# A change to a kernel

A Trainium2 kernel in Tile for eight cores. Each change is traced through the code before it is run; then its result is given, and at the end why.

## The inputs

From the reference program:

~~~python
D_MODEL = 1024
BATCH = 1
SEQ = 512
DEPTH = 2
CHUNK = 64
N_A_LAYERS = DEPTH // 2
N_B_LAYERS = DEPTH - N_A_LAYERS
MIX_WIDTH = D_MODEL
MEM_TOKENS = 256
MEM_HEADS = 4
MEM_WIDTH = D_MODEL // 4
MEM_HEAD_DIM = MEM_WIDTH // MEM_HEADS
A_WIDTH = MIX_WIDTH - MEM_WIDTH
A_HEADS = 4
A_HEAD_DIM = A_WIDTH // A_HEADS
A_CONV = 4
B_HEAD_DIM = 64
B_HEADS = A_WIDTH // B_HEAD_DIM
B_WIDTH = B_HEADS * B_HEAD_DIM
BAND_CHUNKS = 9
BAND = BAND_CHUNKS * CHUNK
KV_PAD = BAND - CHUNK
MAX_REL = 128
REL_SIZE = MAX_REL + CHUNK
D_FF = ((8 * D_MODEL // 3 + 127) // 128) * 128
FFN_CONV = 3
A_IN = 4 * A_WIDTH + 2 * A_HEADS + MEM_WIDTH
B_IN = B_WIDTH + MEM_WIDTH
EPS = 1e-6
kernel_name = "yoco_mlstm_chunkband_memxattn_convffn"
_drawn_inputs = setup_float32
def setup_float32(seed: int = 0) -> dict:
    key = jax.random.key(0)
    ks = jax.random.split(key, 24)
    f32 = jnp.float32
    def nrm(k, shape, scale):
        return jax.random.normal(k, shape, f32) * scale
    gate_b = jnp.concatenate([
        nrm(ks[5], (N_A_LAYERS, A_HEADS), 0.1),
        jnp.linspace(3.0, 6.0, A_HEADS, dtype=f32)[None, :] + nrm(ks[6], (N_A_LAYERS, A_HEADS), 0.1),
    ], axis=-1)
    return {
        "x": nrm(ks[0], (BATCH, SEQ, D_MODEL), 1.0),
        "mem": nrm(ks[1], (BATCH, MEM_TOKENS, D_MODEL), 1.0),
        "norm_mix_g": 1.0 + nrm(ks[2], (DEPTH, D_MODEL), 0.1),
        "norm_ffn_g": 1.0 + nrm(ks[3], (DEPTH, D_MODEL), 0.1),
        "a_w_in": nrm(ks[4], (N_A_LAYERS, D_MODEL, A_IN), D_MODEL ** -0.5),
        "a_gate_b": gate_b,
        "a_conv_w": nrm(ks[7], (N_A_LAYERS, A_CONV, 2 * A_WIDTH), A_CONV ** -0.5),
        "a_conv_b": nrm(ks[8], (N_A_LAYERS, 2 * A_WIDTH), 0.02),
        "a_head_g": 1.0 + nrm(ks[9], (N_A_LAYERS, A_WIDTH), 0.1),
        "a_w_out": nrm(ks[10], (N_A_LAYERS, MIX_WIDTH, D_MODEL), MIX_WIDTH ** -0.5),
        "kv_norm_g": 1.0 + nrm(ks[11], (D_MODEL,), 0.1),
        "w_kv": nrm(ks[12], (D_MODEL, 2 * B_WIDTH), D_MODEL ** -0.5),
        "b_w_in": nrm(ks[13], (N_B_LAYERS, D_MODEL, B_IN), D_MODEL ** -0.5),
        "b_rel_bias": nrm(ks[14], (N_B_LAYERS, B_HEADS, REL_SIZE), 0.5),
        "b_w_out": nrm(ks[15], (N_B_LAYERS, MIX_WIDTH, D_MODEL), MIX_WIDTH ** -0.5),
        "mem_w_kv": nrm(ks[16], (DEPTH, D_MODEL, 2 * MEM_WIDTH), D_MODEL ** -0.5),
        "ffn_w_up": nrm(ks[17], (DEPTH, D_MODEL, 2 * D_FF), D_MODEL ** -0.5),
        "ffn_conv_w": nrm(ks[18], (DEPTH, FFN_CONV, D_FF), FFN_CONV ** -0.5),
        "ffn_conv_b": nrm(ks[19], (DEPTH, D_FF), 0.02),
        "ffn_w_down": nrm(ks[20], (DEPTH, D_FF, D_MODEL), D_FF ** -0.5),
        "final_g": 1.0 + nrm(ks[21], (D_MODEL,), 0.1),
    }
def setup_float32(seed=0):
    import zlib
    import numpy as np
    out = dict(_drawn_inputs(seed))
    spreads = {}
    factors = {'a_conv_b': 7.497, 'kv_norm_g': 2.909, 'ffn_conv_b': 4.31}
    for name, (base, spread) in spreads.items():
        noise = np.random.default_rng([zlib.crc32(name.encode()), seed]).standard_normal(out[name].shape)
        drawn = base * np.exp(spread * noise) if base else spread * noise
        out[name] = __import__('jax').numpy.asarray(drawn.astype(out[name].dtype))
    for name, factor in factors.items():
        out[name] = (out[name] * factor).astype(out[name].dtype)
    return out
def setup_inputs():
    return {k: jnp.asarray(v).astype(jnp.bfloat16) for k, v in setup_float32(0).items()}
~~~

## The kernel

This version passes the check below.

~~~python
import math
import ml_dtypes
import numpy as np
import concourse.bass as bass
from concourse import mybir
BF = mybir.dt.bfloat16
F32 = mybir.dt.float32
ACT = mybir.ActivationFunctionType
ALU = mybir.AluOpType
AX = mybir.AxisListType
GROUPS = [list(range(8))]
ALL = ("core_a", "core_b", "hbm")
EPS = 1e-6
NEG = -1e30
FT = (128, 128, 96)
FO = (0, 128, 256)
def input_shard_spec():
    return {
        "b_rel_bias": (None, ("core_a", "core_b"), None),
        "ffn_conv_w": (None, None, ALL),
        "ffn_conv_b": (None, ALL),
        "a_head_g": (None, ALL),
    }
def _tables():
    t = np.zeros((128, 6, 128), np.float32)
    s = np.arange(128)
    t[:, 0] = np.eye(128)
    t[:, 1] = np.eye(128)[::-1]
    t[:, 2] = 1.0
    t[:96, 3, :96] = 1.0
    t[:, 4] = np.where(s[:, None] <= s[None, :], 0.0, NEG)
    t[:, 5] = np.where(s[:, None] <= s[None, :], 1.0, 0.0)
    f = np.stack([t[:, 0], t[:, 5]], 1)
    t = t[:, :5].astype(ml_dtypes.bfloat16)
    c = np.zeros((128, 5), np.float32)
    c[:96, 0] = 1.0
    c[96:, 1] = 1.0
    c[:, 2] = EPS
    c[:, 3] = 1.0
    c[:, 4] = math.log(EPS / 2)
    return t, f, c
def kernel(tc, ins, outs):
    nc = tc.nc
    out = outs[0]
    tab_np, tabf_np, col_np = _tables()
    tab_d = nc.inline_tensor(tab_np, name="tab_d")
    tabf_d = nc.inline_tensor(tabf_np, name="tabf_d")
    col_d = nc.inline_tensor(col_np, name="col_d")
    edram = nc.dram_tensor("edram", [2, 640], BF)
    def after(a, b):
        tc.add_manual_dep(a.ins, b.ins.name,
                          mybir.DependencyInfo(mybir.DependencyClass.Sync, mybir.DependencyReason.DATA),
                          reason="load pacing")
    with tc.sbuf_pool(name="sb", bufs=1) as sb, tc.sbuf_pool(name="wk", bufs=2) as wk, \
            tc.psum_pool(name="ps", bufs=7) as psp, \
            tc.psum_pool(name="pw", bufs=1) as pwp, \
            tc.manual_schedule(engines={mybir.EngineType.PE, mybir.EngineType.Activation, mybir.EngineType.DVE}), nc.allow_non_contiguous_dma(reason="weights"):
        early_cm = tc.sbuf_pool(name="early", bufs=1)
        where = [early_cm.__enter__()]
        def st(shape, dt, name, pool=None, **kw):
            return (pool or where[0]).tile(shape, dt, name=name, **kw)
        def bank(name, dt=F32):
            return psp.tile([128, 512 if dt == F32 else 1024], dt, name=name, tag="ps")
        def act(o, i, f, bias=0.0, scale=1.0, **kw):
            return nc.scalar.activation(o, i, f, bias=bias, scale=scale, **kw)
        def mm(o, l, r, start, stop):
            return nc.tensor.matmul(o, l, r, start=start, stop=stop, skip_group_check=True)
        pending = []
        def ld(o, i, gate=None, paced=False):
            d = nc.sync.dma_start(out=o, in_=i)
            if gate is not None:
                after(d, gate)
            if paced:
                if len(pending) >= 2:
                    after(d, pending[-2])
                pending.append(d)
            return d
        stt = nc.vector.scalar_tensor_tensor
        tt = nc.vector.tensor_tensor
        x_in = ins["x"][0]
        xt = [st([128, 1024], BF, f"xt{i}") for i in range(4)]
        consts = st([128, 5, 128], BF, "consts", sb)
        ident, anti, ones, onesE, tri = (consts[:, i] for i in range(5))
        for i in range(4):
            ld(xt[i][:], x_in[i * 128:(i + 1) * 128, :])
        grow = st([6, 1024], BF, "grow")
        nc.scalar.dma_start(out=consts[:, 0], in_=tab_d[:, 0])
        nc.scalar.dma_start(out=grow[0:2], in_=ins["norm_mix_g"][:])
        nc.scalar.dma_start(out=grow[2:4], in_=ins["norm_ffn_g"][:])
        nc.gpsimd.dma_start(grow[4:5], ins["kv_norm_g"][:].rearrange("(o n) -> o n", o=1))
        nc.gpsimd.dma_start(grow[5:6], ins["final_g"][:].rearrange("(o n) -> o n", o=1))
        cols = st([128, 5], F32, "cols", sb)
        nc.gpsimd.dma_start(cols[:], col_d[:])
        ft = st([128, 2, 128], F32, "ft")
        nc.gpsimd.dma_start(ft[:], tabf_d[:])
        identf, trif = ft[:, 0], ft[:, 1]
        nc.gpsimd.dma_start(consts[:, 1:5], tab_d[:, 1:5])
        epsc = st([128, 1], F32, "epsc", sb)[:]
        nc.vector.memset(epsc, EPS)
        zt = st([128, 512], BF, "zt", sb)
        nc.vector.memset(zt[:], 0.0)
        zr = st([128, 512], F32, "zr")
        nc.vector.memset(zr[:], 0.0)
        onesf = st([128, 128], F32, "onesf")
        nc.vector.memset(onesf[:], 1.0)
        onesr = st([1, 512], BF, "onesr")
        nc.vector.memset(onesr[:], 1.0)
        wps = pwp.tile([128, 512], F32, name="wps")
        def warm(n):
            for _ in range(n):
                mm(wps[:], zt[:, 0:128], zt[:], True, True)
        pid = nc.sync.partition_id()
        pr = pid // 2
        half = pid % 2
        aw = ins["a_w_in"][0].rearrange("(k p) n -> p k n", p=128)
        wm = st([128, 8, 64], BF, "wm")
        wgt = st([128, 8, 2], BF, "wgt")
        wq = st([128, 8, 256], BF, "wq")
        wk_ = st([128, 8, 256], BF, "wk_")
        wv = st([128, 8, 96], BF, "wv")
        wo = st([128, 8, 96], BF, "wo")
        crow = st([5, 2, 192], BF, "crow")
        brow = st([1, 2, 192], BF, "brow")
        gb = st([128, 2], BF, "gb")
        ld(wq[:], aw[:, :, bass.ds(pr * 192, 256)])
        for q in range(2):
            ld(crow[0:4, q], ins["a_conv_w"][0, :, bass.ds(q * 768 + pr * 192, 192)])
            ld(brow[:, q], ins["a_conv_b"][:, bass.ds(q * 768 + pr * 192, 192)])
        ld(wgt[:, :, 0:1], aw[:, :, bass.ds(3072 + pr, 1)])
        ld(wgt[:, :, 1:2], aw[:, :, bass.ds(3076 + pr, 1)])
        for q in range(2):
            ld(gb[:, q:q + 1], ins["a_gate_b"][0:1, bass.ds(q * 4 + pr, 1)].to_broadcast([128, 1]))
        ld(wk_[:], aw[:, :, bass.ds(768 + pr * 192, 256)])
        memt = st([128, 2, 1024], BF, "memt")
        ld(memt[:], ins["mem"][0].rearrange("(i p) n -> p i n", p=128))
        wmk = st([128, 8, 128], BF, "wmk")
        wmv = st([128, 8, 64], BF, "wmv")
        for l in range(2):
            mw = ins["mem_w_kv"][l].rearrange("(k p) n -> p k n", p=128)
            ld(wmk[:, :, l * 64:l * 64 + 64], mw[:, :, bass.ds(pr * 64, 64)])
            ld(wmv[:, :, l * 32:l * 32 + 32], mw[:, :, bass.ds(256 + pid * 32, 32)])
        ld(wm[:], aw[:, :, bass.ds(3080 + pr * 64, 64)])
        ld(wv[:], aw[:, :, bass.ds(1536 + pid * 96, 96)])
        ld(wo[:], aw[:, :, bass.ds(2304 + pid * 96, 96)])
        xo = st([64, 1024], BF, "xo")
        ld(xo[:], x_in[bass.ds(pid * 64, 64), :])
        hg = st([96, 1], BF, "hg")
        ld(hg[:], ins["a_head_g"][0].rearrange("(c o) -> c o", o=1))
        etab = st([1, 2, 192], BF, "etab")
        ext = st([1, 2, 640], BF, "ext")
        etf = st([1, 2, 192], F32, "etf")
        ld(etab[:, 0], ins["b_rel_bias"][0, bass.ds(half, 1), :])
        ld(etab[:, 1], ins["b_rel_bias"][0, 2:3, :])
        frow = st([8, 352], BF, "frow")
        ld(frow[0:6], ins["ffn_conv_w"][:].rearrange("l t c -> (l t) c"))
        ld(frow[6:8], ins["ffn_conv_b"][:])
        wup = [None, None]
        wdn = [None, None]
        def load_up(l, gate=None):
            wup[l] = st([128, 8, 704], BF, f"wup{l}", sb if l == 0 else None)
            uw = ins["ffn_w_up"][l].rearrange("(k p) n -> p k n", p=128)
            for a in range(2):
                ld(wup[l][:, a * 4:a * 4 + 4, 352:704], uw[:, a * 4:a * 4 + 4, bass.ds(2816 + pid * 352, 352)],
                   gate, True)
            for a in range(2):
                ld(wup[l][:, a * 4:a * 4 + 4, 0:352], uw[:, a * 4:a * 4 + 4, bass.ds(pid * 352, 352)], gate, True)
        def load_dn(l, j, gate=None):
            if j == 0:
                wdn[l] = [sb.tile([128, 8, 1024], BF, name=f"wdn{l}{q}", tag=f"wdn{q}") for q in range(3)]
            dw = ins["ffn_w_down"][l].rearrange("(r x) n -> x r n", x=352)
            for r0 in (0, 2, 4, 6):
                ld(wdn[l][j][:FT[j], r0:r0 + 2], dw[FO[j]:FO[j] + FT[j], r0:r0 + 2, :], gate, True)
        ts = nc.vector.tensor_scalar
        tset = st([128, 1], F32, "tset", sb)
        act(tset[:], epsc, ACT.Sqrt)
        warm(20)
        hT = st([128, 8, 512], BF, "hT")
        ssx = st([128, 4], F32, "ssx")
        rx = st([128, 4], F32, "rx")
        tp = [bank(f"tp{j}", BF) for j in range(4)]
        def xsum(i):
            junk = wk.tile([128, 1024], BF, name="junk")
            if i != 1:
                act(junk[:], xt[i][:], ACT.Square, scale=1.0 / 32, accum_out=ssx[:, i:i + 1])
            else:
                stt(junk[:], xt[i][:], 1.0 / 1024, xt[i][:], ALU.mult, ALU.mult, accum_out=ssx[:, i:i + 1])
        def xroot(i):
            act(rx[:, i:i + 1], ssx[:, i:i + 1], ACT.Sqrt, bias=epsc)
        def xtr(i):
            nc.vector.reciprocal(rx[:, i:i + 1], rx[:, i:i + 1])
            xs = wk.tile([128, 1024], BF, name="xs")
            nc.vector.tensor_scalar_mul(xs[:], xt[i][:], rx[:, i:i + 1])
            for k in range(8):
                c = (k % 2) * 512 + i * 128
                nc.tensor.transpose(tp[k // 2][:, c:c + 128], xs[:, k * 128:(k + 1) * 128], ident)
        xsum(0)
        xsum(1)
        xroot(0)
        xsum(2)
        xroot(1)
        xtr(0)
        warm(3)
        xsum(3)
        xroot(2)
        xtr(1)
        warm(3)
        gallf = st([128, 8, 6], F32, "gallf", sb)
        pt = bank("pt", BF)
        for k in range(8):
            nc.tensor.transpose(pt[:, k * 6:k * 6 + 6], grow[:, k * 128:(k + 1) * 128], ident[0:6, 0:6])
        nc.vector.tensor_copy(gallf[:], pt[:, 0:48].rearrange("p (k g) -> p k g", k=8))
        xtr(2)
        xroot(3)
        act(tset[:], epsc, ACT.Exp)
        warm(3)
        xtr(3)
        for k in range(8):
            src = tp[k // 2][:, (k % 2) * 512:(k % 2) * 512 + 512]
            if k in (1, 3, 5):
                act(hT[:, k], src, ACT.Identity, scale=gallf[:, k, 0:1])
            else:
                nc.vector.tensor_scalar_mul(hT[:, k], src, gallf[:, k, 0:1])
        def proj(w, c0, c1, name, src, ps=None, p0=0):
            n = c1 - c0
            ps = bank(name) if ps is None else ps
            for k in range(8):
                mm(ps[p0:p0 + n], w[:, k, c0:c1], src(k), k == 0, k == 7)
            return ps
        hsrc = lambda k: hT[:, k, :]
        qk = []
        xcs = []
        wqk2 = st([128, 8, 128], BF, "wqk2")
        nc.gpsimd.tensor_copy(wqk2[:, :, 0:64], wq[:, :, 128:192])
        nc.gpsimd.tensor_copy(wqk2[:, :, 64:128], wk_[:, :, 128:192])
        hgh = st([96, 1], F32, "hgh")
        nc.gpsimd.tensor_scalar_mul(hgh[:], hg[:], 0.5)
        def pq_block(b):
            ps = proj((wq, wk_, wqk2)[b], 0, 128, "pq", hsrc)
            xc = st([128, 512], BF, f"xc{b}")
            nc.scalar.copy(xc[:], ps[:])
            xcs.append(xc)
        def conv_block(b):
            xc = xcs[b]
            py = bank("py")
            for j, s in enumerate((0, 1, 2, 3)):
                mm(py[:, s:], dgw[:, b, 3 - s], xc[:, 0:512 - s], j == 0, False)
            if b < 2:
                mm(py[:], brow[:, b, 0:128], onesr[:], False, True)
            else:
                mm(py[0:64], brow[:, 0, 128:192], onesr[:], False, True)
                mm(py[64:128], brow[:, 1, 128:192], onesr[:], False, True)
            th = wk.tile([128, 512], BF, name="th")
            act(th[:], py[:], ACT.Tanh, scale=0.5)
            if b < 2:
                z = st([128, 512], BF, f"qk{b}")
                stt(z[:], th[:], 1.0, py[:], ALU.add, ALU.mult)
                qk.append(z)
            else:
                for h in range(2):
                    z = st([64, 512], BF, f"qk{b + h}")
                    sl = slice(h * 64, h * 64 + 64)
                    stt(z[:], th[sl], 1.0, py[sl], ALU.add, ALU.mult)
                    qk.append(z)
        pq_block(0)
        pg = bank("pg")
        for i in range(4):
            for k in range(8):
                mm(pg[:, i * 2:i * 2 + 2], hT[:, k, i * 128:(i + 1) * 128], wgt[:, k], k == 0, k == 7)
        gt = st([128, 8, 4], F32, "gt")
        gi, gf, e1, lf, pl, aa = (gt[:, i] for i in range(6))
        pgv = pg[:, 0:8].rearrange("p (i g) -> p g i", g=2)
        tt(gf, pgv[:, 1], gb[:, 1:2].to_broadcast([128, 4]), ALU.add)
        stt(e1, gf, -1.0, gf, ALU.mult, ALU.min)
        act(e1, e1, ACT.Exp)
        act(e1, e1, ACT.Ln, bias=cols[:, 3:4])
        tt(gi, pgv[:, 0], gb[:, 0:1].to_broadcast([128, 4]), ALU.add)
        cwf = st([128, 3, 4], F32, "cwf")
        pt = bank("pt", BF)
        for b, (q, c0, n, p0) in enumerate(((0, 0, 128, 0), (1, 0, 128, 0), (0, 128, 64, 0), (1, 128, 64, 64))):
            bb = min(b, 2)
            nc.tensor.transpose(pt[p0:p0 + n, bb * 4:bb * 4 + 4], crow[0:4, q, c0:c0 + n], ident[0:4, 0:4])
        nc.vector.tensor_copy(cwf[:], pt[:, 0:12].rearrange("p (b t) -> p b t", b=3))
        dgw = st([128, 3, 4, 128], BF, "dgw")
        def build_dg(b):
            for t_ in range(4):
                nc.vector.tensor_scalar_mul(dgw[:, b, t_], ident, cwf[:, b, t_:t_ + 1])
        build_dg(0)
        act(tset[:], epsc, ACT.Tanh)
        stt(lf, gf, 0.0, e1, ALU.min, ALU.subtract)
        nc.vector.memset(pl[:, 0:1], 0.0)
        for i in range(1, 4):
            tt(pl[:, i:i + 1], pl[:, i - 1:i], lf[:, i - 1:i], ALU.add)
        build_dg(1)
        pq_block(1)
        pF = bank("pF")
        nc.tensor.matmul(pF[:, 0:4], trif, lf, start=True, stop=False, skip_group_check=True)
        nc.tensor.matmul(pF[:, 0:4], onesf[:], pl, start=False, stop=True, skip_group_check=True)
        Fc = gt[:, 6]
        nc.vector.tensor_copy(Fc, pF[:, 0:4])
        tt(aa, gi, Fc, ALU.subtract)
        acol = gt[:, 7]
        nc.vector.tensor_scalar_add(acol, aa, math.log(0.25 / math.sqrt(192.0)))
        dga = st([128, 4, 128], F32, "dga")
        dgf = st([128, 4, 128], F32, "dgf")
        for dst, col in ((dga, aa), (dgf, Fc)):
            tt(dst[:], identf.unsqueeze(1).to_broadcast([128, 4, 128]), col.unsqueeze(2).to_broadcast([128, 4, 128]),
               ALU.mult)
        conv_block(0)
        pq_block(2)
        pa = bank("pa")
        pfb = bank("pfb")
        nc.tensor.matmul(pa[:], onesf[:], dga[:].rearrange("p i t -> p (i t)"), start=True, stop=True)
        build_dg(2)
        conv_block(1)
        nc.tensor.matmul(pfb[:], onesf[:], dgf[:].rearrange("p i t -> p (i t)"), start=True, stop=True)
        Mb = st([128, 512], F32, "Mb")
        nc.vector.tensor_tensor_scan(Mb[:], pa[:], zr[:], 0.0, ALU.max, ALU.max)
        nmd = st([128, 4, 128], F32, "nmd")
        tt(nmd[:], tri.unsqueeze(1).to_broadcast([128, 4, 128]), Mb[:].rearrange("p (i t) -> p i t", i=4),
           ALU.subtract)
        em = st([128, 512], F32, "em")
        Dm = [st([128, 512 - 128 * i], BF, f"Dm{i}") for i in range(4)]
        mT = st([128, 8, 256], BF, "mT")
        for i in range(2):
            pt = bank("pt", BF)
            for k in range(8):
                nc.tensor.transpose(pt[:, k * 128:(k + 1) * 128], memt[:, i, k * 128:(k + 1) * 128], ident)
            (nc.vector.tensor_copy if i else nc.scalar.copy)(
                mT[:, :, i * 128:(i + 1) * 128], pt[:].rearrange("p (k t) -> p k t", k=8))
        conv_block(2)
        tt(em[:], pfb[:], Mb[:], ALU.add)
        def dmask(i):
            act(Dm[i][:, 0:128], nmd[:, i], ACT.Exp, bias=acol[:, i:i + 1])
            if i < 3:
                act(Dm[i][:, 128:], Mb[:, 128 * (i + 1):512], ACT.Exp, bias=acol[:, i:i + 1], scale=-1.0)
        dmask(0)
        pk = bank("pk")
        for k in range(8):
            mm(pk[:, 0:256], wmk[:, k], mT[:, k], k == 0, k == 7)
        kmT = st([128, 256], BF, "kmT", sb)
        nc.vector.tensor_copy(kmT[:], pk[:, 0:256])
        pv = bank("pv")
        for i in range(2):
            for k in range(8):
                mm(pv[:, i * 64:i * 64 + 64], mT[:, k, i * 128:(i + 1) * 128], wmv[:, k], k == 0, k == 7)
        vm = st([128, 2, 64], BF, "vm", sb)
        nc.vector.tensor_copy(vm[:], pv[:, 0:128].rearrange("p (i d) -> p i d", i=2))
        ps = bank("pqm")
        proj(wm, 0, 64, "pqm", hsrc, ps)
        qm0 = st([64, 512], BF, "qm0")
        nc.scalar.mul(qm0[:], ps[0:64], 0.125)
        dmask(1)
        evac_turn = [0]
        class Unit:
            def __init__(self, i, nk, score, vsel, po, r0, r1):
                self.a = (i, nk, score, vsel, po, r0, r1)
            def front(self):
                i, nk, score, vsel, po, r0, r1 = self.a
                ps = bank("psc")
                score(ps)
                nmx = wk.tile([128, 1], F32, name="nmx", bufs=6)
                nc.vector.tensor_reduce(nmx[:], ps[:, 0:nk], op=ALU.max, axis=AX.X, negate=True)
                self.p = wk.tile([128, 512], BF, name="prob", bufs=5)
                sm = wk.tile([128, 1], F32, name="sm", bufs=6)
                act(self.p[:, 0:nk], ps[:, 0:nk], ACT.Exp, bias=nmx[:], accum_out=sm[:])
                rc = wk.tile([128, 1], F32, name="rc", bufs=6)
                nc.vector.reciprocal(rc[:], sm[:])
                self.dg = wk.tile([128, 128], BF, name="dg", bufs=5)
                nc.vector.tensor_scalar_mul(self.dg[:], ident, rc[:])
            def back(self):
                i, nk, score, vsel, po, r0, r1 = self.a
                pt = bank("ptp")
                for b in range(nk // 128):
                    mm(pt[:, b * 128:(b + 1) * 128], self.p[:, b * 128:(b + 1) * 128], self.dg[:], True, True)
                self.pT = wk.tile([128, 512], BF, name="pT", bufs=4)
                evac_turn[0] = (evac_turn[0] + 1) % 3
                (nc.scalar.copy if evac_turn[0] else nc.vector.tensor_copy)(self.pT[:, 0:nk], pt[:, 0:nk])
            def pv(self):
                i, nk, score, vsel, po, r0, r1 = self.a
                nb = nk // 128
                for b in range(nb):
                    mm(po[r0:r1, i * 128:(i + 1) * 128], vsel(b), self.pT[:, b * 128:(b + 1) * 128],
                       b == 0, b == nb - 1)
        def mem_units(q, kk, l, po):
            return [Unit(i, 256, (lambda ps, i=i: mm(ps[:, 0:256], q[:, i * 128:(i + 1) * 128], kk, True, True)),
                         (lambda b: vm[:, b, l * 32:l * 32 + 32]), po, 96, 128) for i in range(4)]
        mix = st([128, 2, 512], BF, "mix", sb)
        pmo = bank("pmo")
        mu = mem_units(qm0, kmT[0:64], 0, pmo)
        pnum = bank("pnum")
        pden = bank("pden")
        sds = []
        def s_block(i):
            n = 512 - 128 * i
            sl = slice(i * 128, (i + 1) * 128)
            ps = bank("pS")
            mm(ps[:, 0:n], qk[1][:, sl], qk[0][:, i * 128:], True, False)
            mm(ps[:, 0:n], qk[3][:, sl], qk[2][:, i * 128:], False, True)
            sd = wk.tile([128, 512], BF, name="sd", bufs=4)
            tt(sd[:, 0:n], ps[:, 0:n], Dm[i][:], ALU.mult)
            sds.append(sd)
        def n_block(i):
            n = 512 - 128 * i
            mm(pden[:, i * 128:], ones, sds[i][:, 0:n], i == 0, i == 3)
            mm(pnum[0:96, i * 128:], vt[:, i], sds[i][:, 0:n], i == 0, i == 3)
        vt = st([128, 4, 96], BF, "vt")
        og = st([96, 512], BF, "og")
        ogg = st([96, 512], BF, "ogg")
        dmx = st([128, 512], F32, "dmx")
        sqn = st([96, 512], BF, "sqn")
        def vproj():
            pvt = bank("pvt")
            for i in range(4):
                for k in range(8):
                    mm(pvt[:, i * 96:i * 96 + 96], hT[:, k, i * 128:(i + 1) * 128], wv[:, k], k == 0, k == 7)
            nc.scalar.copy(vt[:], pvt[:, 0:384].rearrange("p (i d) -> p i d", i=4))
        def oproj():
            po_ = proj(wo, 0, 96, "po", hsrc)
            act(og[:], po_[0:96], ACT.Tanh, scale=0.5)
            ts(ogg[:], og[:], 1.0, hgh[:], ALU.add, ALU.mult)
        def head_out(a):
            c = slice(a * 256, a * 256 + 256)
            act(sqn[:, c], pnum[0:96, c], ACT.Square)
            act(dmx[:, c], pden[:, c], ACT.Square, scale=math.sqrt(EPS / 2))
            stt(dmx[:, c], dmx[:, c], 1e-36, em[:, c], ALU.max, ALU.max)
            tt(mix[0:96, 0, c], pnum[0:96, c], ogg[:, c], ALU.mult)
        def head_v(a, pss):
            c = slice(a * 256, a * 256 + 256)
            mm(pss[:, c], onesE[0:96], sqn[:, c], True, True)
            stt(mix[:, 1, c], pss[:, c], 1.0 / 192, dmx[:, c], ALU.mult, ALU.add)
        mu[0].front()
        s_block(0)
        mu[1].front()
        dmask(2)
        dmask(3)
        act(em[:], em[:], ACT.Exp, bias=cols[:, 4:5], scale=-2.0)
        s_block(1)
        vproj()
        mu[0].back()
        mu[2].front()
        s_block(2)
        oproj()
        n_block(0)
        mu[1].back()
        mu[3].front()
        s_block(3)
        mu[0].pv()
        n_block(1)
        mu[2].back()
        mu[1].pv()
        n_block(2)
        n_block(3)
        mu[3].back()
        head_out(0)
        pss = bank("pss")
        mu[2].pv()
        head_v(0, pss)
        mu[3].pv()
        head_out(1)
        act(tset[:], epsc, ACT.Sqrt)
        head_v(1, pss)
        nc.scalar.copy(mix[96:128, 0], pmo[96:128])
        xT = st([128, 8, 64], F32, "xT", sb)
        pt = bank("pt", BF)
        for k in range(8):
            nc.tensor.transpose(pt[:, k * 64:(k + 1) * 64], xo[:, k * 128:(k + 1) * 128], ident[0:64, 0:64])
        fpar = st([128, 3, 8], F32, "fpar", sb)
        ptf = bank("ptf", BF)
        for j in range(3):
            nc.tensor.transpose(ptf[0:FT[j], j * 8:j * 8 + 8], frow[:, FO[j]:FO[j] + FT[j]], ident[0:8, 0:8])
        nc.vector.tensor_copy(xT[:], pt[:, 0:512].rearrange("p (k t) -> p k t", k=8))
        for j in range(3):
            nc.vector.tensor_copy(fpar[0:FT[j], j], ptf[0:FT[j], j * 8:j * 8 + 8])
        warm(10)
        nc.vector.memset(ext[:], 0.0)
        nc.vector.tensor_copy(etf[:], etab[:])
        for h in range(2):
            nc.vector.tensor_scalar_add(ext[:, h, 0:383], ext[:, h, 0:383], etf[:, h, 191:192])
            nc.vector.tensor_copy(ext[:, h, 383:575], etab[:, h, ::-1])
            nc.vector.tensor_scalar_add(ext[:, h, 575:640], ext[:, h, 575:640], etf[:, h, 0:1])
        wout0 = st([128, 8, 1024], BF, "wout0", sb, tag="wout")
        ow = ins["a_w_out"][0]
        for r0 in (0, 4):
            ld(wout0[0:96, r0:r0 + 4], ow[r0 * 96:r0 * 96 + 384, :].rearrange("(r p) n -> p r n", p=96), None, True)
        ld(wout0[96:128], ow[768:1024, :].rearrange("(r p) n -> p r n", p=32), None, True)
        load_up(0)
        load_dn(0, 0)
        load_dn(0, 1)
        load_dn(0, 2)
        early_cm.__exit__(None, None, None)
        late_cm = tc.sbuf_pool(name="late", bufs=1, reuse_waits="tile")
        where[0] = late_cm.__enter__()
        mixr = st([128, 8, 2, 64], BF, "mixr", sb)
        with tc.collective(replica_groups=GROUPS, shared_outs=[mixr[:]], sems=1) as cc:
            (s,) = cc.sems
            n = cc.remote_dma_broadcast_einops(mixr[:], mix[:], remote_sem=s, rearrange="R p a (S t) -> S p R a t")
            cc.wait_inc(s, n, acquire=[mixr[:]])
        v2 = st([128, 4, 64], F32, "v2")
        mv = mixr[:].rearrange("p (q h) a t -> p q h a t", h=2)
        tt(v2[:], mv[:, :, 0, 1], mv[:, :, 1, 1], ALU.add)
        rm = st([128, 4, 64], F32, "rm")
        mixn = st([128, 4, 2, 64], BF, "mixn")
        for p in range(2):
            act(rm[:, 2 * p:2 * p + 2], v2[:, 2 * p:2 * p + 2], ACT.Sqrt, bias=cols[:, 1:2], scale=cols[:, 0:1])
        for p in range(2):
            nc.vector.reciprocal(rm[:, 2 * p:2 * p + 2], rm[:, 2 * p:2 * p + 2])
            for h in range(2):
                tt(mixn[:, 2 * p:2 * p + 2, h], mv[:, 2 * p:2 * p + 2, h, 0], rm[:, 2 * p:2 * p + 2], ALU.mult)
        mixf = mixn[:].rearrange("p q h t -> p (q h) t")
        def norm(xin, gi_, name, wm_=8):
            ps = bank("pn")
            xg = []
            for a in range(2):
                sq = wk.tile([128, 4, 64], BF, name="sqx")
                act(sq[:], xin[a], ACT.Square, scale=1.0 / 32)
                for k in range(4):
                    mm(ps[:, 0:64], ones, sq[:, k], a == 0 and k == 0, a == 1 and k == 3)
                if gi_ is None:
                    xg.append(xin[a])
                else:
                    t = wk.tile([128, 4, 64], F32, name="xg")
                    tt(t[:], xin[a], gallf[:, a * 4:a * 4 + 4, gi_:gi_ + 1].to_broadcast([128, 4, 64]), ALU.mult)
                    xg.append(t[:])
            warm(wm_)
            r = wk.tile([128, 64], F32, name="rn")
            act(r[:], ps[:, 0:64], ACT.Sqrt, bias=epsc)
            act(tset[:], epsc, ACT.Tanh)
            nc.vector.reciprocal(r[:], r[:])
            res = []
            for a in range(2):
                h = st([128, 4, 64], BF, f"{name}{a}")
                tt(h[:], xg[a], r[:].unsqueeze(1).to_broadcast([128, 4, 64]), ALU.mult)
                res.append(h)
            return res
        def allgather(h, name):
            res = [st([128, 4, 512], BF, f"{name}{a}", tag=f"ag{a}", bufs=2) for a in range(2)]
            with tc.collective(replica_groups=GROUPS, shared_outs=[g[:] for g in res], sems=2) as cc:
                incs = [cc.remote_dma_broadcast_einops(res[a][:], h[a][:], remote_sem=cc.sems[a],
                                                       repeat="R p k t -> S p k (R t)") for a in range(2)]
                for a in range(2):
                    cc.wait_inc(cc.sems[a], incs[a], acquire=[res[a][:]])
            return lambda k: res[k // 4][:, k % 4, :]
        def addres(ps, xin, name):
            o = st([128, 4, 64], F32, name)
            tt(o[:], ps[:, 0:256].rearrange("p (k t) -> p k t", k=4), xin, ALU.add)
            return o[:]
        def outproj(w, m, xin, name):
            pd = [bank("pout") for _ in range(2)]
            for a, rs in ((0, range(4)), (1, range(4)), (0, range(4, 8)), (1, range(4, 8))):
                for r in rs:
                    for c in range(4):
                        mm(pd[a][:, c * 64:c * 64 + 64], w[:, r, (a * 4 + c) * 128:(a * 4 + c + 1) * 128], m(r),
                           r == 0 and c == 0, r == 7)
            return [addres(pd[a], xin[a], f"{name}{a}") for a in range(2)]
        def ffn(l, xin, gi_, name, in_window, after_send):
            h = norm(xin, gi_, f"h{name}")
            src = allgather(h, f"ag{name}")
            w = wup[l]
            pgs = [None] * 3
            pus = [None] * 3
            gate = []
            def up(dst, j, off, ks):
                if dst[j] is None:
                    dst[j] = bank("pup")
                for k in ks:
                    m_ = mm(dst[j][0:FT[j]], w[:, k, off + FO[j]:off + FO[j] + FT[j]], src(k), k == 0, k == 7)
                return m_
            lo, hi = range(4), range(4, 8)
            up(pgs, 0, 352, lo)
            up(pus, 0, 0, lo)
            g_ = up(pgs, 0, 352, hi)
            in_window(g_)
            up(pus, 0, 0, hi)
            up(pgs, 1, 352, range(8))
            up(pgs, 2, 352, range(8))
            up(pus, 1, 0, range(8))
            up(pus, 2, 0, range(8))
            ar_ = [st([FT[j], 8, 64], BF, f"ar{name}{j}") for j in range(3)]
            with tc.collective(replica_groups=GROUPS, shared_outs=[g[:] for g in ar_], sems=3) as cc:
                incs = []
                ys, zs = [], []
                def conv(j):
                    n = FT[j]
                    y = wk.tile([128, 512], F32, name="y")
                    act(y[:n], pgs[j][:n], ACT.Identity, bias=fpar[:n, j, 6 + l:7 + l],
                        scale=fpar[:n, j, l * 3 + 2:l * 3 + 3])
                    for s in (1, 2):
                        stt(y[:n, s:], pgs[j][:n, 0:512 - s], fpar[:n, j, l * 3 + 2 - s:l * 3 + 3 - s], y[:n, s:],
                            ALU.mult, ALU.add)
                    ys.append(y)
                def silu(j):
                    n = FT[j]
                    th = wk.tile([128, 512], BF, name="th")
                    act(th[:n], ys[j][:n], ACT.Tanh, scale=0.5)
                    z = wk.tile([128, 512], BF, name="z", bufs=3)
                    stt(z[:n], th[:n], 1.0, ys[j][:n], ALU.add, ALU.mult)
                    zs.append(z)
                def send(j):
                    n = FT[j]
                    a_ = st([n, 512], BF, f"a{name}{j}")
                    stt(a_[:], pus[j][:n], 0.5, zs[j][:n], ALU.mult, ALU.mult)
                    incs.append(cc.remote_dma_broadcast_einops(ar_[j][:], a_[:], remote_sem=cc.sems[j],
                                                               rearrange="R p (S t) -> S p R t"))
                conv(0)
                silu(0)
                send(0)
                conv(1)
                silu(1)
                conv(2)
                send(1)
                silu(2)
                act(tset[:], epsc, ACT.Sqrt)
                send(2)
                after_send()
                for j in range(3):
                    cc.wait_inc(cc.sems[j], incs[j], acquire=[ar_[j][:]])
            pd = [bank("pd") for _ in range(2)]
            seen = [False, False]
            def down(a, j):
                for r in range(8):
                    for c in range(4):
                        mm(pd[a][:, c * 64:c * 64 + 64],
                           wdn[l][j][:FT[j], r, (a * 4 + c) * 128:(a * 4 + c + 1) * 128], ar_[j][:, r],
                           not seen[a], j == 2 and r == 7)
                        seen[a] = True
            down(0, 0)
            down(1, 0)
            down(0, 1)
            down(1, 1)
            down(0, 2)
            x0 = addres(pd[0], xin[0], f"x{name}0")
            down(1, 2)
            x1_ = addres(pd[1], xin[1], f"x{name}1")
            return [x0, x1_]
        xTh = [xT[:, a * 4:a * 4 + 4] for a in range(2)]
        x1 = outproj(wout0, lambda r: mixf[:, r], xTh, "x1")
        w1q = st([128, 8, 128], BF, "w1q")
        w1k = st([128, 8, 128], BF, "w1k")
        w1v = st([128, 8, 96], BF, "w1v")
        w1m = st([128, 8, 64], BF, "w1m")
        bias = [st([128, 512], BF, f"bias{h}") for h in range(2)]
        wout1_ = [None]
        def window0(gate):
            ld(edram[:].rearrange("(o h) e -> o h e", o=1), ext[:])
            ed = edram[:]
            for h in range(2):
                ld(bias[h][:], bass.AP(tensor=ed.tensor, offset=h * 640, ap=[[1, 128], [1, 512]]))
                nc.gpsimd.memset(bias[h][64:128, 448:512], NEG)
            bw = ins["b_w_in"][0].rearrange("(k p) n -> p k n", p=128)
            kw = ins["w_kv"].rearrange("(k p) n -> p k n", p=128)
            own = pr * 192 + half * 64
            ld(w1m[:], bw[:, :, bass.ds(768 + pr * 64, 64)], gate, True)
            ld(w1q[:, :, 0:64], bw[:, :, bass.ds(own, 64)], gate, True)
            ld(w1q[:, :, 64:128], bw[:, :, bass.ds(pr * 192 + 128, 64)], gate, True)
            ld(w1k[:, :, 0:64], kw[:, :, bass.ds(own, 64)], gate, True)
            ld(w1k[:, :, 64:128], kw[:, :, bass.ds(pr * 192 + 128, 64)], gate, True)
            ld(w1v[:, :, 0:64], kw[:, :, bass.ds(own + 768, 64)], gate, True)
            ld(w1v[:, :, 64:96], kw[:, :, bass.ds(pr * 192 + half * 32 + 896, 32)], gate, True)
            wout1 = wout1_[0] = st([128, 8, 1024], BF, "wout1", sb, tag="wout")
            ow = ins["b_w_out"][0]
            ov = ow[0:768, :].rearrange("(q x) n -> x q n", x=192)
            w1o = wout1[:].rearrange("p (q h) n -> p q h n", h=2)
            for h in range(2):
                ld(w1o[0:64, :, h], ov[h * 64:h * 64 + 64], gate, True)
                ld(w1o[64:96, :, h], ov[128 + h * 32:160 + h * 32], gate, True)
            ld(wout1[96:128], ow[768:1024, :].rearrange("(r p) n -> p r n", p=32), gate, True)
            load_up(1, gate)
        def fold1():
            for k in range(8):
                nc.vector.tensor_scalar_mul(w1m[:, k], w1m[:, k], gallf[:, k, 1:2])
                nc.vector.tensor_scalar_mul(w1q[:, k], w1q[:, k], gallf[:, k, 1:2])
            for k in range(8):
                nc.vector.tensor_scalar_mul(w1k[:, k], w1k[:, k], gallf[:, k, 4:5])
                nc.vector.tensor_scalar_mul(w1v[:, k], w1v[:, k], gallf[:, k, 4:5])
        x2 = ffn(0, x1, 2, "f0", window0, fold1)
        y1 = norm(x2, None, "y1")
        src = allgather(y1, "agy")
        pq = bank("pq1")
        pk = bank("pk1")
        pqm = bank("pqm")
        for ks in (range(4), range(4, 8)):
            for k in ks:
                mm(pqm[64:128], w1m[:, k], src(k), k == 0, k == 7)
            for k in ks:
                gate1 = mm(pq[:], w1q[:, k], src(k), k == 0, k == 7)
            for k in ks:
                mm(pk[:], w1k[:, k], src(k), k == 0, k == 7)
        qm1 = st([128, 512], BF, "qm1")
        nc.scalar.mul(qm1[64:128], pqm[64:128], 0.125)
        load_dn(1, 0, gate1)
        load_dn(1, 1, gate1)
        load_dn(1, 2, gate1)
        po1 = bank("po1")
        mu = mem_units(qm1[64:128], kmT[64:128], 1, po1)
        mu[0].front()
        mu[1].front()
        qT = [st([64, 512], BF, f"qT{h}") for h in range(2)]
        kT = [st([64, 512], BF, f"kT{h}") for h in range(2)]
        nc.scalar.mul(qT[0][:], pq[0:64], 0.125)
        nc.vector.tensor_scalar_mul(qT[1][:], pq[64:128], 0.125)
        nc.scalar.copy(kT[0][:], pk[0:64])
        nc.vector.tensor_copy(kT[1][:], pk[64:128])
        pvt = bank("pvt")
        for i in range(4):
            for k in range(8):
                mm(pvt[:, i * 96:i * 96 + 96], src(k)[:, i * 128:(i + 1) * 128], w1v[:, k], k == 0, k == 7)
        v1 = st([128, 4, 96], BF, "v1")
        nc.scalar.copy(v1[:], pvt[:, 0:384].rearrange("p (i d) -> p i d", i=4))
        def band(h, i):
            nk = 128 * (i + 1)
            def score(ps):
                mm(ps[:, 0:nk], qT[h][:, i * 128:(i + 1) * 128], kT[h][:, 0:nk], True, False)
                mm(ps[:, 0:nk], anti, bias[h][:, 512 - nk:512], False, True)
            c0, c1 = (0, 64) if h == 0 else (64, 96)
            return Unit(i, nk, score, (lambda b: v1[:, b, c0:c1]), po1, c0, c1)
        units = mu + [band(h, i) for i in (3, 2, 1, 0) for h in range(2)]
        nf, nb, npv = 2, 0, 0
        while npv < len(units):
            if nf < len(units):
                units[nf].front()
                nf += 1
            if nb < len(units) and nb < nf - 3 or nf == len(units) and nb < nf:
                units[nb].back()
                nb += 1
            if npv < nb - 1 or nb == len(units):
                units[npv].pv()
                npv += 1
        mix1 = st([128, 512], BF, "mix1")
        nc.vector.tensor_copy(mix1[:, 256:512], po1[:, 256:512])
        nc.scalar.copy(mix1[:, 0:256], po1[:, 0:256])
        act(tset[:], epsc, ACT.Sqrt)
        warm(8)
        mixr1 = st([128, 8, 64], BF, "mixr1")
        with tc.collective(replica_groups=GROUPS, shared_outs=[mixr1[:]], sems=1) as cc:
            (s,) = cc.sems
            n = cc.remote_dma_broadcast_einops(mixr1[:], mix1[:], remote_sem=s, rearrange="R p (S t) -> S p R t")
            cc.wait_inc(s, n, acquire=[mixr1[:]])
        x3 = outproj(wout1_[0], lambda r: mixr1[:, r], x2, "x3")
        def window1(gate):
            pass
        x4 = ffn(1, x3, 3, "f1", window1, lambda: None)
        hf = norm(x4, 5, "hf", 0)
        pt = bank("pt", BF)
        for k in range(8):
            nc.tensor.transpose(pt[0:64, k * 128:(k + 1) * 128], hf[k // 4][:, k % 4], ident)
        fin = st([64, 1024], BF, "fin")
        nc.vector.tensor_copy(fin[:], pt[0:64])
        allo = st([64, 8, 1024], BF, "allo", sb, tag="wdn0")
        with tc.collective(replica_groups=GROUPS, shared_outs=[allo[:]], sems=1) as cc:
            (s,) = cc.sems
            n = cc.remote_dma_broadcast_einops(allo[:], fin[:], remote_sem=s, repeat="R p n -> S p R n")
            cc.wait_inc(s, n, acquire=[allo[:]])
        nc.sync.dma_start(out=out[0].rearrange("(r p) n -> p r n", p=64), in_=allo[:])
        late_cm.__exit__(None, None, None)
~~~

## The check

Each version is built for the chip and then run in the instruction-level simulator with its race detector on. The run must end, and the outputs must be finite and agree with the reference within bounds. A version can fail by a data race, a semaphore race, a deadlock, NaN or inf, wrong values, a read of memory that it has not written, or a refusal by the build. The simulator fills memory that was never written with NaN and refuses most reads of bytes that still belong to an earlier tile. Tile gives a tile its slot at its first write; tiles of one tag take their slots in the order in which the code first writes them, while other ready work may be reordered; a deadlock over slots is found when the kernel is built.

## Change 1, to the kernel above

~~~diff
--- before.py
+++ after.py
@@ -173,7 +173,7 @@
         ts = nc.vector.tensor_scalar
         tset = st([128, 1], F32, "tset", sb)
         act(tset[:], epsc, ACT.Sqrt)
-        warm(20)
+        warm(12)
         hT = st([128, 8, 512], BF, "hT")
         ssx = st([128, 4], F32, "ssx")
         rx = st([128, 4], F32, "rx")
@@ -198,21 +198,21 @@
         xroot(0)
         xsum(2)
         xroot(1)
+        gallf = st([128, 8, 6], F32, "gallf", sb)
+        ptg = bank("pt", BF)
+        for k in range(8):
+            nc.tensor.transpose(ptg[:, k * 6:k * 6 + 6], grow[:, k * 128:(k + 1) * 128], ident[0:6, 0:6])
         xtr(0)
-        warm(3)
+        warm(2)
         xsum(3)
         xroot(2)
         xtr(1)
-        warm(3)
-        gallf = st([128, 8, 6], F32, "gallf", sb)
-        pt = bank("pt", BF)
-        for k in range(8):
-            nc.tensor.transpose(pt[:, k * 6:k * 6 + 6], grow[:, k * 128:(k + 1) * 128], ident[0:6, 0:6])
-        nc.vector.tensor_copy(gallf[:], pt[:, 0:48].rearrange("p (k g) -> p k g", k=8))
+        warm(1)
+        nc.vector.tensor_copy(gallf[:], ptg[:, 0:48].rearrange("p (k g) -> p k g", k=8))
         xtr(2)
         xroot(3)
         act(tset[:], epsc, ACT.Exp)
-        warm(3)
+        warm(1)
         xtr(3)
         for k in range(8):
             src = tp[k // 2][:, (k % 2) * 512:(k % 2) * 512 + 512]
@@ -229,6 +229,7 @@
         hsrc = lambda k: hT[:, k, :]
         qk = []
         xcs = []
+        pqs = []
         wqk2 = st([128, 8, 128], BF, "wqk2")
         nc.gpsimd.tensor_copy(wqk2[:, :, 0:64], wq[:, :, 128:192])
         nc.gpsimd.tensor_copy(wqk2[:, :, 64:128], wk_[:, :, 128:192])
@@ -236,9 +237,23 @@
         nc.gpsimd.tensor_scalar_mul(hgh[:], hg[:], 0.5)
         def pq_block(b):
             ps = proj((wq, wk_, wqk2)[b], 0, 128, "pq", hsrc)
+            pqs.append(ps)
+            if b == 1:
+                xcs.append(None)
+                return
             xc = st([128, 512], BF, f"xc{b}")
             nc.scalar.copy(xc[:], ps[:])
             xcs.append(xc)
+        def conv_dve(b):
+            y = st([128, 512], F32, "yc")
+            act(y[:], pqs[b][:], ACT.Identity, bias=cbf[:, b:b + 1], scale=cwf[:, b, 3:4])
+            for s_ in (1, 2, 3):
+                stt(y[:, s_:], pqs[b][:, 0:512 - s_], cwf[:, b, 3 - s_:4 - s_], y[:, s_:], ALU.mult, ALU.add)
+            th = wk.tile([128, 512], BF, name="th")
+            act(th[:], y[:], ACT.Tanh, scale=0.5)
+            z = st([128, 512], BF, f"qk{b}")
+            stt(z[:], th[:], 1.0, y[:], ALU.add, ALU.mult)
+            qk.append(z)
         def conv_block(b):
             xc = xcs[b]
             py = bank("py")
@@ -280,6 +295,10 @@
             bb = min(b, 2)
             nc.tensor.transpose(pt[p0:p0 + n, bb * 4:bb * 4 + 4], crow[0:4, q, c0:c0 + n], ident[0:4, 0:4])
         nc.vector.tensor_copy(cwf[:], pt[:, 0:12].rearrange("p (b t) -> p b t", b=3))
+        cbf = st([128, 2], F32, "cbf")
+        ptb = bank("ptb", BF)
+        nc.tensor.transpose(ptb[:, 0:1], brow[0:1, 1, 0:128], ident[0:1, 0:1])
+        nc.vector.tensor_copy(cbf[:, 1:2], ptb[:, 0:1])
         dgw = st([128, 3, 4, 128], BF, "dgw")
         def build_dg(b):
             for t_ in range(4):
@@ -290,8 +309,8 @@
         nc.vector.memset(pl[:, 0:1], 0.0)
         for i in range(1, 4):
             tt(pl[:, i:i + 1], pl[:, i - 1:i], lf[:, i - 1:i], ALU.add)
-        build_dg(1)
         pq_block(1)
+        conv_block(0)
         pF = bank("pF")
         nc.tensor.matmul(pF[:, 0:4], trif, lf, start=True, stop=False, skip_group_check=True)
         nc.tensor.matmul(pF[:, 0:4], onesf[:], pl, start=False, stop=True, skip_group_check=True)
@@ -305,13 +324,15 @@
         for dst, col in ((dga, aa), (dgf, Fc)):
             tt(dst[:], identf.unsqueeze(1).to_broadcast([128, 4, 128]), col.unsqueeze(2).to_broadcast([128, 4, 128]),
                ALU.mult)
-        conv_block(0)
         pq_block(2)
+        qm0 = st([64, 512], BF, "qm0")
+        pqm = proj(wm, 0, 64, "pqm", hsrc)
+        nc.scalar.mul(qm0[:], pqm[0:64], 0.125)
         pa = bank("pa")
         pfb = bank("pfb")
         nc.tensor.matmul(pa[:], onesf[:], dga[:].rearrange("p i t -> p (i t)"), start=True, stop=True)
         build_dg(2)
-        conv_block(1)
+        conv_dve(1)
         nc.tensor.matmul(pfb[:], onesf[:], dgf[:].rearrange("p i t -> p (i t)"), start=True, stop=True)
         Mb = st([128, 512], F32, "Mb")
         nc.vector.tensor_tensor_scan(Mb[:], pa[:], zr[:], 0.0, ALU.max, ALU.max)
@@ -334,6 +355,20 @@
             if i < 3:
                 act(Dm[i][:, 128:], Mb[:, 128 * (i + 1):512], ACT.Exp, bias=acol[:, i:i + 1], scale=-1.0)
         dmask(0)
+        vt = st([128, 4, 96], BF, "vt")
+        og = st([96, 512], BF, "og")
+        ogg = st([96, 512], BF, "ogg")
+        def vproj():
+            pvt = bank("pvt")
+            for i in range(4):
+                for k in range(8):
+                    mm(pvt[:, i * 96:i * 96 + 96], hT[:, k, i * 128:(i + 1) * 128], wv[:, k], k == 0, k == 7)
+            nc.scalar.copy(vt[:], pvt[:, 0:384].rearrange("p (i d) -> p i d", i=4))
+        def oproj():
+            po_ = proj(wo, 0, 96, "po", hsrc)
+            act(og[:], po_[0:96], ACT.Tanh, scale=0.5)
+            ts(ogg[:], og[:], 1.0, hgh[:], ALU.add, ALU.mult)
+        vproj()
         pk = bank("pk")
         for k in range(8):
             mm(pk[:, 0:256], wmk[:, k], mT[:, k], k == 0, k == 7)
@@ -345,10 +380,7 @@
                 mm(pv[:, i * 64:i * 64 + 64], mT[:, k, i * 128:(i + 1) * 128], wmv[:, k], k == 0, k == 7)
         vm = st([128, 2, 64], BF, "vm", sb)
         nc.vector.tensor_copy(vm[:], pv[:, 0:128].rearrange("p (i d) -> p i d", i=2))
-        ps = bank("pqm")
-        proj(wm, 0, 64, "pqm", hsrc, ps)
-        qm0 = st([64, 512], BF, "qm0")
-        nc.scalar.mul(qm0[:], ps[0:64], 0.125)
+        oproj()
         dmask(1)
         evac_turn = [0]
         class Unit:
@@ -403,21 +435,8 @@
             n = 512 - 128 * i
             mm(pden[:, i * 128:], ones, sds[i][:, 0:n], i == 0, i == 3)
             mm(pnum[0:96, i * 128:], vt[:, i], sds[i][:, 0:n], i == 0, i == 3)
-        vt = st([128, 4, 96], BF, "vt")
-        og = st([96, 512], BF, "og")
-        ogg = st([96, 512], BF, "ogg")
         dmx = st([128, 512], F32, "dmx")
         sqn = st([96, 512], BF, "sqn")
-        def vproj():
-            pvt = bank("pvt")
-            for i in range(4):
-                for k in range(8):
-                    mm(pvt[:, i * 96:i * 96 + 96], hT[:, k, i * 128:(i + 1) * 128], wv[:, k], k == 0, k == 7)
-            nc.scalar.copy(vt[:], pvt[:, 0:384].rearrange("p (i d) -> p i d", i=4))
-        def oproj():
-            po_ = proj(wo, 0, 96, "po", hsrc)
-            act(og[:], po_[0:96], ACT.Tanh, scale=0.5)
-            ts(ogg[:], og[:], 1.0, hgh[:], ALU.add, ALU.mult)
         def head_out(a):
             c = slice(a * 256, a * 256 + 256)
             act(sqn[:, c], pnum[0:96, c], ACT.Square)
@@ -435,11 +454,9 @@
         dmask(3)
         act(em[:], em[:], ACT.Exp, bias=cols[:, 4:5], scale=-2.0)
         s_block(1)
-        vproj()
         mu[0].back()
         mu[2].front()
         s_block(2)
-        oproj()
         n_block(0)
         mu[1].back()
         mu[3].front()
@@ -641,10 +658,10 @@
         bias = [st([128, 512], BF, f"bias{h}") for h in range(2)]
         wout1_ = [None]
         def window0(gate):
-            ld(edram[:].rearrange("(o h) e -> o h e", o=1), ext[:])
+            ld(edram[:].rearrange("(o h) e -> o h e", o=1), ext[:], gate)
             ed = edram[:]
             for h in range(2):
-                ld(bias[h][:], bass.AP(tensor=ed.tensor, offset=h * 640, ap=[[1, 128], [1, 512]]))
+                ld(bias[h][:], bass.AP(tensor=ed.tensor, offset=h * 640, ap=[[1, 128], [1, 512]]), gate)
                 nc.gpsimd.memset(bias[h][64:128, 448:512], NEG)
             bw = ins["b_w_in"][0].rearrange("(k p) n -> p k n", p=128)
             kw = ins["w_kv"].rearrange("(k p) n -> p k n", p=128)
~~~

### Trace

1. Hunks in order.
- `warm(20)` becomes 12 and the later warms shrink: bank `wps` only.
- The `grow` transposes move ahead of `xtr(0)` under the name `ptg`; the `gallf` copy follows `xtr(1)`. Tag "ps".
- `pqs` is new; `pq_block(1)` keeps its PSUM tile and appends `None` to `xcs`.
- `conv_dve` is new: tiles `yc`, `th`, `qk1`.
- `cbf` is new, with bank `ptb` and a transpose of `brow[0:1, 1, 0:128]`.
- `build_dg(1)` is dropped; `conv_block(0)` moves before `pF`.
- `qm0`/`pqm` move to just after `pq_block(2)`; `conv_dve(1)` replaces `conv_block(1)`.
- `vproj`, `oproj` and their tiles move up, before and after the `pk`/`pv` work.
- `window0`: the `edram` store and both `bias` loads gain `gate`.

2. Warm-up: `wps` is written with start and stop and never read, in its own pool. The counts carry no values.

3. `ptg`: who holds the seven "ps" banks at the start? First writes now run `ptg`, tp0, tp1, tp2, tp3, so five banks are held. `ptg` is freed by the `gallf` copy, which DVE meets after the `xtr(1)` scaling and before the one in `xtr(2)`. That copy needs only the PE transposes issued before `xtr(0)`. They need `grow` (four DMAs, rows 0:2, 2:4, 4, 5) and `ident`, none of which waits for PE or DVE. `gallf` is first read in the `hT` evacuation, after the copy.

4. Bank rotation onward, with strict reuse as the worst case: ptg 0, tp 1–4, pq0 5, pg 6, pt 0, ptb 1, pq1 2, py0 3, pF 4, pq2 5, pqm 6, pa 0, pfb 1, then the first memory transpose wants 2. Slot 2 is pq1, whose last readers are in `conv_dve(1)`, printed before those transposes. Next: pt 3, py2 4, pvt 5, pk 6, pv 0, po 1. Slot 0 was pa, read by the scan; slot 1 was pfb, read by `tt(em[:], pfb[:], ...)`; both precede. In the attention part pden, pnum and pmo are the long holders, and four banks still rotate; `pvt` and `po` no longer interleave there, so pressure falls.

5. Does the new engine order cycle? PE: pq0, pg, crow transposes, ptb, pq1, py0, pF, pq2, pqm, pa, pfb. ACT: copy pq0, Exp, Ln, Tanh preload, th0, copy pq2, `qm0`, then yc. DVE: gf, e1, gi, cwf copy, cbf copy, `build_dg(0)`, lf, pl, the z of block 0, Fc, aa, dga, dgf, `build_dg(2)`, the three taps. py0 wants dgw[0], which needs cwf, which needs the crow transposes: all earlier. pF wants `pl`, earlier than DVE's z0. Fc wants pF, and DVE reaches it after z0, which wants th0 on ACT, which wants py0. Each arrow points backwards in printed order.

6. `conv_dve(1)` by hand. s=0: ACT Identity of pq1 with scale cwf[:,1,3] and bias cbf[:,1]. s=1: y[1:512] += pq1[0:511] * cwf[:,1,2]; s=3: y[3:512] += pq1[0:509] * cwf[:,1,0]. The old form used `dgw[:, b, 3 - s]` with `xc[:, 0:512 - s]`, the same taps. The old bias was `brow[:, b, 0:128]` with b=1; the new one is `brow[0:1, 1, 0:128]`. Only cbf column 1 is written, and only column 1 is read. The bf16 rounding of the projection disappears, so accuracy does not drop.

7. Operands: each stt of the three taps has one PSUM tensor (pq1) and one SBUF tensor (y), so the one-PSUM-input limit is kept. Input and output y coincide exactly, at one rate and one address. Scalars are fp32 [128,1]. ACT reading PSUM with pointer scale and bias is legal.

8. The `ptb` transpose: one bf16 element per partition, an odd count. The Trainium skill's PSUM page says a PE transpose of 2-byte elements writes pairs, and a last slot without a partner is paired with zero. The element sits at offset 0, so it takes the low half and zeros fill slot 1. Only `ptb[:, 0:1]` is read. Values are right; whether some builder check dislikes width 1 is not shown.

9. Lists: is `qk` still in order? Appends come from block 0, `conv_dve(1)`, then block 2 twice: qk0, qk1, qk2, qk3. `xcs` is [xc0, None, xc2]; `conv_block` is called only with 0 and 2. dgw[:,1] is unwritten, and no remaining call reads it.

10. Moved reads: `wm`, `wv`, `wo` come from ungated sync loads into once-used tiles, so earlier use merely waits. `hgh` is made on gpsimd before. `vt` is written before `n_block(0)`, `ogg` before `head_out(0)`. `kmT` still precedes `mu[0].front()`. `ps` at kernel level is no longer bound, and later functions bind their own.

11. Space. Per partition, padded to 32 bytes: sb 86,400 (wdn 49,152, wout 16,384, wup0 11,264, the rest 9,600); wk 36,160; early before the change about 88,128. Sum 210,688 of about 208 KiB. The change adds yc 2,048 and cbf 32 and removes xc1 1,024: 211,744, leaving about 1,100. Tight, but it fits by this sum.

12. `window0`: can the gated `ext` read close a cycle? `ext` belongs to `early`, which has exited, and `late` reuses those bytes. The store now waits for `g_`, so any late tile lying over `ext` and needed before `g_` would wait for the store and hang. The tiles needed are v2, rm, mixn, x1, hf0 and the gather buffers. Counted in printed order with the two-slot gather tags, and the weights and bias declared between, they end near 31,232; by first write near 22,500. `ext` sits in early at about 38,752–41,312 by printed order, or much later by first write, since its memset is among the last. No overlap in either counting, assuming both pools start at one base; the allocator itself is not printed. By printed order `wup1` (31,232–42,496) may lie over `ext`, but its loads come after `g_` anyway and can wait for the store.

13. Queue effects of the gate: later sync loads in that window already carried `gate`, so the sync queue gains no new block on earlier work. The gpsimd memset of `bias` waits for the load, hence for `g_`; the gather that feeds `g_` is sent before that memset in the code, on every core, so no core withholds data another needs for its own gate. `bias` is first read in `band`, long after; load after store through `edram` remains a tracked dependence.

14. Weighing: no certain fault was found. Residual risks, in order: a hang through reuse of `ext`, a shortage of space beyond the roughly 1,100 bytes, a builder refusal of the one-column transpose. The riskiest new access is the late read of `ext`, closed by the layout count in step 12; for the convolution, `cwf[:, b, 3 - s_:4 - s_]` closes the tap order. The forecast is a pass.

Verdict before the run: it passes the check (chance of passing: 82 in 100).

### Result

The version deadlocked.

~~~text
concourse.bass_interp.DeadlockException: Deadlock detected!
Core 0, ins I-744, BassTilePoolBoundary (release boundary of pool early) from kernel.py::507 deadlocked waiting for instruction I-897, InstDMACopy from kernel.py::70 to complete in instruction I-744
Core 0, ins I-744, BassTilePoolBoundary (release boundary of pool early) from kernel.py::507 deadlocked waiting for instruction I-2088, BassTileRelease from test.py::544 to start in instruction I-744
Core 0, ins I-745, BassTilePoolBoundary (alloc boundary of pool late) from kernel.py::509 deadlocked waiting for instruction I-744, BassTilePoolBoundary (release boundary of pool early) from kernel.py::507 to start in instruction I-745
Core 0, ins I-755, InstTensorTensor from kernel.py::517 deadlocked waiting for instruction I-745, BassTilePoolBoundary (alloc boundary of pool late) from kernel.py::509 to complete in instruction I-755
Core 0, ins I-758, InstActivation from kernel.py::65 deadlocked waiting for instruction I-755, InstTensorTensor from kernel.py::517 to complete in instruction I-758
Core 0, ins I-758, InstActivation from kernel.py::65 deadlocked waiting for instruction I-745, BassTilePoolBoundary (alloc boundary of pool late) from kernel.py::509 to complete in instruction I-758
Core 0, ins I-759, InstActivation from kernel.py::65 deadlocked waiting for instruction I-755, InstTensorTensor from kernel.py::517 to complete in instruction I-759
Core 0, ins I-759, InstActivation from kernel.py::65 deadlocked waiting for instruction I-745, BassTilePoolBoundary (alloc boundary of pool late) from kernel.py::509 to complete in instruction I-759
Core 0, ins I-759, InstActivation from kernel.py::65 deadlocked waiting for in
~~~

## Trying a fix

The message, cut at its end, says that I-744, the release boundary of pool early, waits for the DMA I-897 and for the start of the release I-2088. Pool late's boundary I-745 waits for I-744, and I-755 and I-758 wait for I-745. The one DMA traced after `early_cm.__exit__` that touches an early tile is the `edram` store, which reads `ext`; I-2088 is likely that tile's release. The change gave that store `gate`, that is `g_`. `g_` needs the gather of h, which needs v2 and the other tiles of late, hence I-745: a cycle. The overlap count of step 12 does not help, because the boundary waits for the store wherever `ext` lies. A repair must free the store of `g_`. Both bias loads write late tiles only, so their gate can stay.

~~~diff
--- before.py
+++ after.py
@@ -659,5 +659,5 @@
         wout1_ = [None]
         def window0(gate):
-            ld(edram[:].rearrange("(o h) e -> o h e", o=1), ext[:], gate)
+            ld(edram[:].rearrange("(o h) e -> o h e", o=1), ext[:])
             ed = edram[:]
             for h in range(2):
~~~

Without `gate` the store depends only on the writes of `ext`, all made before the pool ends, so I-744 can complete and late can open. The bias loads still wait for `g_` and for the store; neither holds the early pool. The run got past the build, so space and the one-column transpose were accepted there. What remains is a fault that the hang hid: wrong values in the moved convolution, or a race beside the gated loads. Both look unlikely. Chance of passing: 90 in 100.

The patched version passed the check.

The pass confirms that the store's gate closed the cycle. The patch cures the fault for the check; the patched version was not run on a chip. It gives up the store's gate only; both bias loads stay gated. The forecast's "The run got past the build" is false: the deadlock stopped the build. The try's "A repair must free the store of `g_`" is too strict: a gated store would also leave the release of `early` alone if `ext` lived in `sb`, a form that was not counted for space. No hunk was tested alone.

## Why change 1 failed

The deciding rule is shown by the message: a first write in `late` waits for that pool's alloc boundary, which waits for the whole release of `early`, a read of `ext` written after `early_cm.__exit__` included.

Before the change the same boundary stood, but `ld(edram[:].rearrange("(o h) e -> o h e", o=1), ext[:])` had no gate and needed nothing from `late`.

On a chip. The build stops while the instructions are being ordered, so no program exists and nothing reaches a chip.

The trace in hindsight. Step 12 asked the right question and closed it wrongly. It assumed that only a `late` tile lying over `ext` would wait for the store, and closed with "No overlap in either counting". The sums of its printed-order layout recount correctly, but separate addresses did not save this version. How `reuse_waits="tile"` narrows such waits is not shown by the message.

The printed order gave the warning: `early_cm.__exit__(None, None, None)`, then `late_cm.__enter__()`, then a read of `ext` made to wait for a matmul fed by `late` tiles.

Step 13 checked the gate against the sync queue and the gpsimd memset but left the pool release out of its chain. Step 14 ranked a hang through `ext` first among the residual risks, yet let the layout count settle it. The space and one-column transpose risks that it also named did not stop the patched version, which keeps both.

To carry over. When a wait is added to an instruction that reads or writes a tile of a pool already exited, follow the chain from that pool's release boundary through the first writes of the next pool that reuses its bytes to what the wait needs; a tile-by-tile address count that shows no overlap inside such pools does not close it.
